# Scheduling of the three SSM state scans against the weight matmuls: interleaving order and pacing offset

A Trainium2 kernel in Tile, reviewed for correctness before it was run.

## The reference

~~~python
import math
import jax, jax.numpy as jnp
from jax import lax
import numpy as np
D_MODEL = 1024
BATCH = 1
SEQ = 512
DEPTH = 1
DEC_BATCH = 8
DEC_SEQ = 1
PAST_LEN = 2048
PAGE_SIZE = 128
SSM_WIDTH = D_MODEL
SSM_GROUP = 16
SSM_GROUPS = SSM_WIDTH // SSM_GROUP
SSM_STATE = 64
SSM_CHUNK = 128
DT_MIN = 0.001
DT_MAX = 0.1
HEAD_DIM = 64
HEADS_PER_GROUP = 4
DIL_WINDOWS = (128, 512, 2048)
DIL_RATES = (1, 4, 16)
N_DIL_GROUPS = 3
ATTN_HEADS = N_DIL_GROUPS * HEADS_PER_GROUP
ATTN_WIDTH = ATTN_HEADS * HEAD_DIM
SLOT_WIDTH = HEADS_PER_GROUP * HEAD_DIM
Q_BLOCK = 128
ALIBI_MAX_EXP = 8.0
D_FF = 2816
RMS_EPS = 1e-6
IN_WIDTH = SSM_WIDTH + 3 * ATTN_WIDTH + 2 * D_MODEL
kernel_name = "hybrid_s5_dilated_attn_macaron_step"
F32 = jnp.float32
def _rmsnorm(x, w):
    x32 = x.astype(F32)
    y = x32 * lax.rsqrt(jnp.mean(x32 * x32, axis=-1, keepdims=True) + RMS_EPS)
    return (y * w.astype(F32)).astype(x.dtype)
def _swiglu(h, w_gate, w_up, w_down):
    return (jax.nn.silu(h @ w_gate) * (h @ w_up)) @ w_down
def _cmul(ar, ai, br, bi):
    return ar * br - ai * bi, ar * bi + ai * br
def _scan_op(e1, e2):
    a1r, a1i, b1r, b1i = e1
    a2r, a2i, b2r, b2i = e2
    ar, ai = _cmul(a2r, a2i, a1r, a1i)
    br, bi = _cmul(a2r, a2i, b1r, b1i)
    return ar, ai, br + b2r, bi + b2i
def _s5_discretise(lambda_re, lambda_im, b_re, b_im, log_dt):
    lr = jnp.minimum(lambda_re.astype(F32), -1e-4)
    li = lambda_im.astype(F32)
    dt = jnp.exp(log_dt.astype(F32))[:, None]
    mag = jnp.exp(lr * dt)
    abar_re = mag * jnp.cos(li * dt)
    abar_im = mag * jnp.sin(li * dt)
    nr = abar_re - 1.0
    ni = abar_im
    den = lr * lr + li * li
    fr = (nr * lr + ni * li) / den
    fi = (ni * lr - nr * li) / den
    bbar_re, bbar_im = _cmul(fr[..., None], fi[..., None], b_re.astype(F32), b_im.astype(F32))
    return abar_re, abar_im, bbar_re, bbar_im
def _s5_scan(u, h0_re, h0_im, abar_re, abar_im, bbar_re, bbar_im, c_re, c_im):
    bt, length = u.shape[:2]
    chunk = SSM_CHUNK if length % SSM_CHUNK == 0 else length
    n_chunks = length // chunk
    uc = u.reshape(bt, n_chunks, chunk, SSM_GROUPS, SSM_GROUP).swapaxes(0, 1)
    a_shape = (bt, chunk, SSM_GROUPS, SSM_STATE)
    ar = jnp.broadcast_to(abar_re, a_shape)
    ai = jnp.broadcast_to(abar_im, a_shape)
    c_re32 = c_re.astype(F32)
    c_im32 = c_im.astype(F32)
    def step(carry, u_blk):
        hr, hi = carry
        br = jnp.einsum('btgc,gpc->btgp', u_blk, bbar_re)
        bi = jnp.einsum('btgc,gpc->btgp', u_blk, bbar_im)
        pr, pi, sr, si = lax.associative_scan(_scan_op, (ar, ai, br, bi), axis=1)
        xr = pr * hr[:, None] - pi * hi[:, None] + sr
        xi = pr * hi[:, None] + pi * hr[:, None] + si
        y = jnp.einsum('btgp,gkp->btgk', xr, c_re32) - jnp.einsum('btgp,gkp->btgk', xi, c_im32)
        return (xr[:, -1], xi[:, -1]), y
    (hr, hi), ys = lax.scan(step, (h0_re, h0_im), uc)
    return ys.swapaxes(0, 1).reshape(bt, length, SSM_WIDTH), hr, hi
def _dilated_attention(q, kv, q_pos, window, dilation, slopes):
    dist = jnp.arange(window // dilation + 1, dtype=jnp.int32) * dilation
    penalty = slopes[:, None] * dist.astype(F32)[None, :]
    def attend(q_blk, pos_blk):
        idx = pos_blk[:, None] - dist[None, :]
        valid = idx >= 0
        kv_g = jnp.take(kv, jnp.maximum(idx, 0), axis=1)
        s = jnp.einsum('bqhd,bqkhd->bhqk', q_blk, kv_g[:, :, :, 0], preferred_element_type=F32)
        s = s - penalty[None, :, None, :]
        s = jnp.where(valid[None, None], s, -jnp.inf)
        m = jnp.max(s, axis=-1, keepdims=True)
        p = jnp.exp(s - m)
        den = jnp.sum(p, axis=-1, keepdims=True)
        o = jnp.einsum('bhqk,bqkhd->bqhd', (p / den).astype(kv.dtype), kv_g[:, :, :, 1])
        lse = (m + jnp.log(den))[..., 0].transpose(0, 2, 1)
        return o, lse
    bt, lq = q.shape[:2]
    if lq % Q_BLOCK == 0 and lq > Q_BLOCK:
        nb = lq // Q_BLOCK
        qb = q.reshape(bt, nb, Q_BLOCK, HEADS_PER_GROUP, HEAD_DIM).swapaxes(0, 1)
        pb = q_pos.reshape(nb, Q_BLOCK)
        o, lse = lax.map(lambda a: attend(a[0], a[1]), (qb, pb))
        o = o.swapaxes(0, 1).reshape(bt, lq, HEADS_PER_GROUP, HEAD_DIM)
        lse = lse.swapaxes(0, 1).reshape(bt, lq, HEADS_PER_GROUP)
        return o, lse
    return attend(q, q_pos)
def _layer(x, h0_re, h0_im, kv_past, keep_rows, p, slopes):
    bt, length = x.shape[:2]
    x = x + 0.5 * _swiglu(_rmsnorm(x, p['ffn1_norm']), p['ffn1_w_gate'], p['ffn1_w_up'], p['ffn1_w_down'])
    h = _rmsnorm(x, p['mix_norm'])
    z = h @ p['w_in']
    cuts = [SSM_WIDTH, SSM_WIDTH + ATTN_WIDTH, SSM_WIDTH + 2 * ATTN_WIDTH,
            SSM_WIDTH + 3 * ATTN_WIDTH, SSM_WIDTH + 3 * ATTN_WIDTH + D_MODEL]
    u_a, q, k, v, g_a, g_b = jnp.split(z, cuts, axis=-1)
    abar_re, abar_im, bbar_re, bbar_im = _s5_discretise(
        p['ssm_lambda_re'], p['ssm_lambda_im'], p['ssm_b_re'], p['ssm_b_im'], p['ssm_log_dt'])
    u32 = u_a.astype(F32)
    y_ssm, hr, hi = _s5_scan(u32, h0_re.astype(F32), h0_im.astype(F32),
                             abar_re, abar_im, bbar_re, bbar_im, p['ssm_c_re'], p['ssm_c_im'])
    y_ssm = jax.nn.gelu(y_ssm + p['ssm_d'].astype(F32) * u32).astype(x.dtype)
    y_a = y_ssm * jax.nn.sigmoid(y_ssm @ p['w_glu'])
    hs = (bt, length, N_DIL_GROUPS, HEADS_PER_GROUP, HEAD_DIM)
    q = _rmsnorm(q.reshape(hs), p['q_gain']) * (HEAD_DIM ** -0.5)
    k = _rmsnorm(k.reshape(hs), p['k_gain'])
    kv_new = jnp.stack([k, v.reshape(hs)], axis=3)
    outs, lses, new_kv = [], [], []
    for g in range(N_DIL_GROUPS):
        kv_g = kv_new[:, :, g]
        if kv_past is None:
            kv_all = kv_g
            offset = 0
        else:
            kv_all = jnp.concatenate([kv_past[g].astype(kv_g.dtype), kv_g], axis=1)
            offset = kv_past[g].shape[1]
        pos = offset + jnp.arange(length, dtype=jnp.int32)
        o, lse = _dilated_attention(q[:, :, g], kv_all, pos, DIL_WINDOWS[g], DIL_RATES[g], slopes[g])
        outs.append(o)
        lses.append(lse)
        new_kv.append(kv_all[:, kv_all.shape[1] - keep_rows[g]:])
    mix_w = jax.nn.softmax(jnp.stack(lses, axis=0), axis=0)
    o_b = jnp.sum(mix_w[..., None] * jnp.stack(outs, axis=0).astype(F32), axis=0)
    o_b = o_b.astype(x.dtype).reshape(bt, length, SLOT_WIDTH)
    merged = jax.nn.sigmoid(g_a) * (y_a @ p['w_proj_a']) + jax.nn.sigmoid(g_b) * (o_b @ p['w_proj_b'])
    x = x + merged @ p['w_out']
    x = x + 0.5 * _swiglu(_rmsnorm(x, p['ffn2_norm']), p['ffn2_w_gate'], p['ffn2_w_up'], p['ffn2_w_down'])
    return x, hr.astype(h0_re.dtype), hi.astype(h0_im.dtype), new_kv
def setup_inputs(seed: int = 0) -> dict:
    key = jax.random.key(seed)
    ks = iter(jax.random.split(key, 40))
    nrm = lambda shape, s: jax.random.normal(next(ks), shape, F32) * s
    L = DEPTH
    inp = {}
    inp['x_prompt'] = nrm((BATCH, SEQ, D_MODEL), 1.0)
    inp['x_sample'] = nrm((DEC_BATCH, DEC_SEQ, D_MODEL), 1.0)
    inp['state_ssm_re'] = nrm((L, DEC_BATCH, SSM_GROUPS, SSM_STATE), 0.5)
    inp['state_ssm_im'] = nrm((L, DEC_BATCH, SSM_GROUPS, SSM_STATE), 0.5)
    for w in DIL_WINDOWS:
        inp['cache_kv_w%d' % w] = nrm((L, DEC_BATCH, min(w, PAST_LEN), 2, HEADS_PER_GROUP, HEAD_DIM), 1.0)
    inp['ffn1_norm'] = 1.0 + nrm((L, D_MODEL), 0.02)
    inp['ffn1_w_gate'] = nrm((L, D_MODEL, D_FF), D_MODEL ** -0.5)
    inp['ffn1_w_up'] = nrm((L, D_MODEL, D_FF), D_MODEL ** -0.5)
    inp['ffn1_w_down'] = nrm((L, D_FF, D_MODEL), D_FF ** -0.5)
    inp['mix_norm'] = 1.0 + nrm((L, D_MODEL), 0.02)
    inp['w_in'] = nrm((L, D_MODEL, IN_WIDTH), D_MODEL ** -0.5)
    inp['ssm_lambda_re'] = -0.5 + nrm((L, SSM_GROUPS, SSM_STATE), 0.01)
    inp['ssm_lambda_im'] = jnp.pi * jnp.arange(SSM_STATE, dtype=F32) + nrm((L, SSM_GROUPS, SSM_STATE), 0.01)
    inp['ssm_b_re'] = nrm((L, SSM_GROUPS, SSM_STATE, SSM_GROUP), (2 * SSM_GROUP) ** -0.5)
    inp['ssm_b_im'] = nrm((L, SSM_GROUPS, SSM_STATE, SSM_GROUP), (2 * SSM_GROUP) ** -0.5)
    inp['ssm_c_re'] = nrm((L, SSM_GROUPS, SSM_GROUP, SSM_STATE), SSM_STATE ** -0.5)
    inp['ssm_c_im'] = nrm((L, SSM_GROUPS, SSM_GROUP, SSM_STATE), SSM_STATE ** -0.5)
    inp['ssm_d'] = nrm((L, SSM_WIDTH), 1.0)
    inp['ssm_log_dt'] = jax.random.uniform(next(ks), (L, SSM_GROUPS), F32,
                                           minval=math.log(DT_MIN), maxval=math.log(DT_MAX))
    inp['w_glu'] = nrm((L, SSM_WIDTH, SSM_WIDTH), SSM_WIDTH ** -0.5)
    inp['q_gain'] = 1.0 + nrm((L, HEAD_DIM), 0.02)
    inp['k_gain'] = 1.0 + nrm((L, HEAD_DIM), 0.02)
    inp['w_proj_a'] = nrm((L, SSM_WIDTH, D_MODEL), SSM_WIDTH ** -0.5)
    inp['w_proj_b'] = nrm((L, SLOT_WIDTH, D_MODEL), SLOT_WIDTH ** -0.5)
    inp['w_out'] = nrm((L, D_MODEL, D_MODEL), D_MODEL ** -0.5)
    inp['ffn2_norm'] = 1.0 + nrm((L, D_MODEL), 0.02)
    inp['ffn2_w_gate'] = nrm((L, D_MODEL, D_FF), D_MODEL ** -0.5)
    inp['ffn2_w_up'] = nrm((L, D_MODEL, D_FF), D_MODEL ** -0.5)
    inp['ffn2_w_down'] = nrm((L, D_FF, D_MODEL), D_FF ** -0.5)
    return inp
def reference(x_prompt, x_sample, state_ssm_re, state_ssm_im, cache_kv_w128, cache_kv_w512, cache_kv_w2048,
              ffn1_norm, ffn1_w_gate, ffn1_w_up, ffn1_w_down, mix_norm, w_in,
              ssm_lambda_re, ssm_lambda_im, ssm_b_re, ssm_b_im, ssm_c_re, ssm_c_im, ssm_d, ssm_log_dt,
              w_glu, q_gain, k_gain, w_proj_a, w_proj_b, w_out,
              ffn2_norm, ffn2_w_gate, ffn2_w_up, ffn2_w_down):
    slopes = jnp.exp2(-ALIBI_MAX_EXP * jnp.arange(1, ATTN_HEADS + 1, dtype=F32) / ATTN_HEADS)
    slopes = slopes.reshape(N_DIL_GROUPS, HEADS_PER_GROUP)
    yp, ys = x_prompt, x_sample
    p_re, p_im, s_re, s_im = [], [], [], []
    p_kv = [[], [], []]
    s_kv = [[], [], []]
    for l in range(DEPTH):
        p = dict(ffn1_norm=ffn1_norm[l], ffn1_w_gate=ffn1_w_gate[l], ffn1_w_up=ffn1_w_up[l],
                 ffn1_w_down=ffn1_w_down[l], mix_norm=mix_norm[l], w_in=w_in[l],
                 ssm_lambda_re=ssm_lambda_re[l], ssm_lambda_im=ssm_lambda_im[l],
                 ssm_b_re=ssm_b_re[l], ssm_b_im=ssm_b_im[l], ssm_c_re=ssm_c_re[l], ssm_c_im=ssm_c_im[l],
                 ssm_d=ssm_d[l], ssm_log_dt=ssm_log_dt[l], w_glu=w_glu[l], q_gain=q_gain[l], k_gain=k_gain[l],
                 w_proj_a=w_proj_a[l], w_proj_b=w_proj_b[l], w_out=w_out[l],
                 ffn2_norm=ffn2_norm[l], ffn2_w_gate=ffn2_w_gate[l], ffn2_w_up=ffn2_w_up[l],
                 ffn2_w_down=ffn2_w_down[l])
        h0 = jnp.zeros((yp.shape[0], SSM_GROUPS, SSM_STATE), yp.dtype)
        keep_p = tuple(min(w, yp.shape[1]) for w in DIL_WINDOWS)
        yp, hr, hi, kvp = _layer(yp, h0, h0, None, keep_p, p, slopes)
        past = (cache_kv_w128[l], cache_kv_w512[l], cache_kv_w2048[l])
        keep_s = tuple(c.shape[1] for c in past)
        ys, sr, si, kvs = _layer(ys, state_ssm_re[l], state_ssm_im[l], past, keep_s, p, slopes)
        p_re.append(hr)
        p_im.append(hi)
        s_re.append(sr)
        s_im.append(si)
        for g in range(N_DIL_GROUPS):
            p_kv[g].append(kvp[g])
            s_kv[g].append(kvs[g])
    return (yp, ys,
            jnp.stack(p_re), jnp.stack(p_im),
            jnp.stack(p_kv[0]), jnp.stack(p_kv[1]), jnp.stack(p_kv[2]),
            jnp.stack(s_re), jnp.stack(s_im),
            jnp.stack(s_kv[0]), jnp.stack(s_kv[1]), jnp.stack(s_kv[2]))
_drawn_inputs = setup_inputs
def setup_inputs(seed=0):
    import zlib
    import numpy as np
    out = dict(_drawn_inputs(seed))
    spreads = {}
    factors = {'ffn1_norm': 6.572,
     'mix_norm': 7.622,
     'ssm_lambda_re': 56.425,
     'q_gain': 40.858,
     'k_gain': 15.216,
     'ffn2_norm': 21.535,
     'ssm_c_re': 5.072,
     'ssm_c_im': 4.885}
    for name, (base, spread) in spreads.items():
        noise = np.random.default_rng([zlib.crc32(name.encode()), seed]).standard_normal(out[name].shape)
        drawn = base * np.exp(spread * noise) if base else spread * noise
        out[name] = __import__('jax').numpy.asarray(drawn.astype(out[name].dtype))
    for name, factor in factors.items():
        out[name] = (out[name] * factor).astype(out[name].dtype)
    return out
~~~

## The kernel before

This version read memory that it had not written, or went out of bounds:

~~~text
RuntimeError: Attempt to read data for sbuf tensor XS0_4788 (id: 289) accessed memory that's potentially conflicting with
  - bri_1369 (line 437, 
~~~

Parts that the change does not touch are left out, as marked.

~~~python
import math
from contextlib import ExitStack
import numpy as np
import concourse.bass as bass
import concourse.tile as tile
from concourse import mybir
from concourse.masks import make_identity
F32 = mybir.dt.float32
F32R = mybir.dt.float32r
I32 = mybir.dt.int32
AF = mybir.ActivationFunctionType
ALU = mybir.AluOpType
AX = mybir.AxisListType
PSUM = bass.MemoryType.PSUM
DRAM = bass.MemoryType.DRAM
D = 1024
DFF = 2816
NT = 520
H = 260
QW = 130
KB = 8
FB = 22
PARTS = ((0, 8), (8, 15), (15, 22))
NP = 32
CW = 144
NC = 136
LENS = (128, 512, 2048)
DILS = (1, 4, 16)
EPS = 1e-6
MAGIC = 12582912.0
WARM = 2
FIRST = (8, 0, 9, 1, 2, 10, 3, 11, 4, 5, 12, 6, 7)
K1 = 5
EARLY = 2
ENTER = 3
RB = 7
GROUPS = (16, 8, 8)
SC = 2.3
SG = 2.3
LV = (14, 14, 15, 15, 17, 18, 19, 20)
NB = (15, 15, 16, 16, 17, 17, 18, 18, 19, 19, 20, 20, 21)
AT = (22, 23, 24, 24, 25, 25, 26, 27, 27, 28, 28, 29, 30, 30, 31, 32, 32, 33, 35)
KS = (27, 28, 28, 29, 29, 30, 31, 31)
SM = (32, 32, 36, 38, 38)
YB = (25, 25, 26, 26, 27, 28, 29, 30)
NL = 6
KV = 8
GA = 3
WIN_ORDER = (8, 9, *range(8), *range(10, 42))
WR, WS, AHEAD = 2, 6, 3
def build(tc, A):
    nc = tc.nc
    V, S, G, T = nc.vector, nc.scalar, nc.gpsimd, nc.tensor
# ... lines 54 to 57 left out
    def pool(stack, name, bufs=1, space=None):
        kw = {} if space is None else {"space": space}
        return stack.enter_context(tc.tile_pool(name=name, bufs=bufs, **kw))
# ... lines 61 to 66 left out
    uD = dp.tile([KB, 128, 4, CW], F32, name="uD")
    xD = dp.tile([KB, 128, NT], F32, name="xD")
    gD = dp.tile([16, 128, NT], F32, name="gD")
    pD = dp.tile([128, NP, 2, 64], F32, name="pD")
    qD = dp.tile([128, NP, 3, 64], F32, name="qD")
    kD = dp.tile([D, 112], F32, name="kD")
    yD = dp.tile([NP, 2, 16, 4, NC], F32, name="yD")
    qkD = dp.tile([8, 1536], F32, name="qkD")
    vD = dp.tile([8, 768], F32, name="vD")
    tD = dp.tile([2, 512, 8], F32, name="tD")
    rD = dp.tile([3, NT], F32, name="rD")
    hD = dp.tile([24, NT], F32, name="hD")
    wD = dp.tile([4, 1024], F32, name="wD")
    snD = dp.tile([8, 12], F32, name="snD")
    pnD = dp.tile([32, 3], F32, name="pnD")
    state = {"big": None}
    def col(name, shape, ap):
        t = cp.tile(shape, F32, name=name)
# ... lines 85 to 99 left out
    def behind(t):
        pace = tp.tile([1, 2], F32, name="pace", tag="pace", bufs=2)
# ... lines 102 to 134 left out
    raws = Ring([wp.tile([128, 1024], F32, name=f"wr{i}") for i in range(WR)])
    whs = Ring([wp.tile([128, 512], F32R, name=f"wh{i}") for i in range(WS)])
    wls = Ring([wp.tile([128, 512], F32R, name=f"wl{i}") for i in range(WS)])
# ... lines 138 to 158 left out
    def wnext():
        while len(ahead) < AHEAD:
            n = len(ahead)
            wfetch()
# ... lines 163 to 165 left out
    def bigs(stack, name, n):
        p = pool(stack, name, space=PSUM)
        return Ring([p.tile([128, 2, 512], F32, name=f"{name}{i}") for i in range(n)])
# ... lines 169 to 190 left out
    def tmp(tag, bufs=2):
        return tp.tile([128, NT], F32, name="t_" + tag, tag=tag, bufs=bufs)
# ... lines 193 to 200 left out
    class Norm:
# ... lines 202 to 205 left out
        def add(self, x, squares=True):
            m = len(self.xs)
            w = wn[:, self.wi * KB + m:self.wi * KB + m + 1]
            xh = xp.tile([128, NT], F32R, name="xh", tag="xh", bufs=KB)
            xl = xp.tile([128, NT], F32R, name="xl", tag="xl", bufs=KB)
# ... lines 211 to 215 left out
        def add_square(self, x):
            if not self.sq:
                self.acc = tp.tile([128, NT], F32, name="acc", tag="acc", bufs=1)
# ... lines 219 to 224 left out
        def finish(self, mark=lambda i: None, urgent=False):
            self.Q = tp.tile([128, QW], F32, name="Rq", tag="Rq", bufs=1)
            ps = s1p.tile([128, 512], F32, name="s1")
# ... lines 228 to 232 left out
            R = tp.tile([128, NT], F32, name="R", tag="R", bufs=1)
# ... lines 234 to 238 left out
            for hf in range(2):
                ps = s1p.tile([128, 512], F32, name="s1")
# ... lines 241 to 245 left out
    def split(pool_, th, tl, src, bufs, scale=None):
        h = pool_.tile([128, NT], F32R, name=th, tag=th, bufs=bufs)
        l = pool_.tile([128, NT], F32R, name=tl, tag=tl, bufs=bufs)
# ... lines 249 to 300 left out
    ones = cp.tile([128, 32], F32, name="ones")
    V.memset(ones, 1.0)
    ps = s1p.tile([128, 512], F32, name="s1")
# ... lines 304 to 306 left out
    X = [pf.tile([128, NT], F32, name="x", tag="x", bufs=KB) for m in range(KB)]
# ... lines 308 to 314 left out
    ident = cp.tile([128, 128], F32, name="ident")
# ... lines 316 to 330 left out
    def ssm_build():
        t32 = lambda name: sb.tile([128, NP], F32, name=name)
# ... lines 333 to 338 left out
        bre, bim, cre, cim = (sb.tile([128, NP, 16], F32, name=n) for n in ("bre", "bim", "cre", "cim"))
        for t, n in ((bre, "b_re"), (bim, "b_im"), (cre, "c_re"), (cim, "c_im")):
            dma(t, A[n].rearrange("p (a b) -> p a b", b=16))
        zer = sb.tile([16, 48], F32, name="zer")
        G.memset(zer, 0.0)
        later(kD.rearrange("(a c) f -> c a f", c=16)[:, :, 0:48], zer.unsqueeze(1).broadcast_to([16, 64, 48]))
        dsk = sb.tile([128, KB], F32, name="dsk")
        dma(dsk, A["dskip"])
        eye = sb.tile([128, 16], F32, name="eye")
# ... lines 348 to 391 left out
        wq = [sb.tile([128, NP, 5], F32, name=n) for n in ("wqr", "wqi")]
# ... lines 393 to 435 left out
        yield
        brr, bri = (sb.tile([128, NP, 16], F32, name=n) for n in ("brr", "bri"))
        t1 = sb.tile([128, 640], F32, name="st1")
        t2 = sb.tile([128, 640], F32, name="st2")
        v3 = lambda t: t[:, 0:512].rearrange("p (a b) -> p a b", b=16)
        bc = lambda t: t.unsqueeze(2).broadcast_to([128, NP, 16])
        cmul(brr, bri, bc(fr), bc(fi), bre, bim, v3(t1), v3(t2))
        yield
        pb = [sb.tile([128, 8, 4, 16], F32, name=n) for n in ("pbr", "pbi")]
        qb = [sb.tile([128, 8, 5, 16], F32, name=n) for n in ("qbr", "qbi")]
        bb2 = [sb.tile([128, 8, 2, 16], F32, name=n) for n in ("bpr", "bpi")]
        for t in bb2:
            G.memset(t, 0.0)
        for qt in range(4):
            pr = slice(qt * 8, qt * 8 + 8)
            t1v = t1[:, 0:512].rearrange("p (a s c) -> p a s c", s=4, c=16)
            t2v = t2[:, 0:512].rearrange("p (a s c) -> p a s c", s=4, c=16)
            def wrev(t):
                w = t[:, pr, 0:4]
                r = bass.AP(tensor=w.tensor, offset=w.offset + 3, ap=[list(w.ap[0]), list(w.ap[1]), [-1, 4], [0, 16]])
                return r
            bb = lambda t: t[:, pr].unsqueeze(2).broadcast_to([128, 8, 4, 16])
            for o, (x0, x1), op in ((pb[0], (brr, bri), ALU.subtract), (pb[1], (bri, brr), ALU.add)):
                V.tensor_tensor(t1v, wrev(wq[0]), bb(x0), ALU.mult)
                V.tensor_tensor(t2v, wrev(wq[1]), bb(x1), ALU.mult)
                V.tensor_tensor(o, t1v, t2v, op)
                yield
            for ri in range(2):
                ps = s1p.tile([128, 512], F32, name="s1")
                for j in range(4):
                    T.transpose(ps[:, j * 128:(j + 1) * 128], pb[ri][:, j * 2:j * 2 + 2].rearrange("p a s c -> p (a s c)"), ident)
                st = sb.tile([128, 512], F32, name="pst", bufs=2)
                S.activation(st, ps, AF.Copy)
                for a in range(2):
                    for g2 in range(2):
                        r = slice(g2 * 64, g2 * 64 + 64)
                        put(pD[r, qt * 8 + a:qt * 8 + 8:2, ri], st[a * 64:a * 64 + 64].rearrange("p (a b) -> p a b", b=128)[:, :, r])
                yield
            t1v = t1[:, 0:640].rearrange("p (a s c) -> p a s c", s=5, c=16)
            t2v = t2[:, 0:640].rearrange("p (a s c) -> p a s c", s=5, c=16)
            cb = lambda t: t[:, pr].unsqueeze(2).broadcast_to([128, 8, 5, 16])
            wb = lambda t: t[:, pr].unsqueeze(3).broadcast_to([128, 8, 5, 16])
            for o, (x0, x1), op in ((qb[0], (cre, cim), ALU.subtract), (qb[1], (cim, cre), ALU.add)):
                V.tensor_tensor(t1v, wb(wq[0]), cb(x0), ALU.mult)
                V.tensor_tensor(t2v, wb(wq[1]), cb(x1), ALU.mult)
                if op == ALU.add:
                    V.tensor_scalar(t1[:, 0:640], t1[:, 0:640], -1.0, None, op0=ALU.mult)
                    op = ALU.subtract
                V.tensor_tensor(o, t1v, t2v, op)
                yield
            for ri in range(2):
                dma(qD[:, pr, ri], qb[ri].rearrange("p a s c -> p a (s c)")[:, :, 16:80])
                for g2 in range(2):
                    r = slice(g2 * 64, g2 * 64 + 64)
                    S.activation(bb2[ri][r, :, g2], (brr, bri)[ri][r, pr], AF.Copy)
            for u in range(2):
                ps = s1p.tile([128, 512], F32, name="s1")
                for ri in range(2):
                    for j in range(4):
                        T.matmul(ps[j * 32:j * 32 + 32, 0:64], lhsT=bb2[ri][:, u * 4 + j].rearrange("p h c -> p (h c)"),
                                 rhs=qb[ri][:, u * 4 + j, 0:4].rearrange("p s c -> p (s c)"), start=ri == 0, stop=ri == 1)
                ks = sb.tile([128, 64], F32, name="ks", bufs=2)
                S.activation(ks, ps[:, 0:64], AF.Copy)
                m = qt * 2 + u
                V.scalar_tensor_tensor(ks[:, 0:16], eye, dsk[:, m:m + 1], ks[:, 0:16], op0=ALU.mult, op1=ALU.add)
                dma(kD[m * 128:(m + 1) * 128, 48:112], ks)
            yield
        kv_ = kD.rearrange("(a h c) f -> c a h f", h=2, c=16)
        for g2 in range(2):
            for s in range(4):
                r0 = g2 * 64 + s * 16
                later(qD[r0:r0 + 16, :, 2], kv_[:, :, g2, (3 - s) * 16:(3 - s) * 16 + 64])
        yield
    W4, W32 = ([cp.tile([128, 2, NP], F32, name=f"{n}{i}") for i in range(2)] for n in ("W4", "W32"))
    A1 = cp.tile([128, 2, NP], F32, name="A1")
    building = ssm_build()
    def fill1():
        next(building, None)
    hold = {}
    def last1(m, c, x):
        if m == 0:
            hold["n"] = Norm(1)
        x = X[m]
        dma(xD[m], x)
        hold["n"].add(x)
    ffn(pf, n1.xs, R1, X, last1, fill1, first)
    for _ in building:
        pass
    ffn1.close()
    mid = ExitStack()
    bigB = ExitStack()
    state["big"] = bigs(bigB, "bigB", 2)
    sps = ExitStack()
    sp = pool(sps, "sp", bufs=2, space=PSUM)
    qkp = pool(mid, "qkp")
    atp = pool(mid, "atp")
    n2 = hold["n"]
    R2 = n2.finish(urgent=True)
    sel = atp.tile([128, 46], F32, name="sel")
    dma(sel, A["sel"])
    ss = sp.tile([128, 512], F32, name="sb", tag="sb")
    qk = []
    def qk_block(b, between=None):
        ps = big()
        mm(ps, wnext(), n2.xs, between=between)
        t = qkp.tile([128, NT], F32, name="qk", tag="qk", bufs=12)
        S.activation(two(t), pv(ps), AF.Copy)
        qk.append(t)
        sq = tmp("sq")
        S.activation(sq, t, AF.Square)
        for q in range(4):
            T.matmul(ss[q * 32:q * 32 + 24, 0:QW], lhsT=sel[:, 22 - 2 * b:46 - 2 * b], rhs=sq[:, q * QW:(q + 1) * QW],
                     start=b == 0, stop=b == 11)
    qk_block(0)
    qk_block(1)
    ssm = ExitStack()
    smp = pool(ssm, "smp")
    starts = [sum(GROUPS[:h]) for h in range(3)]
    XS = [smp.tile([128, 2, n, 160], F32, name=f"XS{h}") for h, n in enumerate(GROUPS)]
    for ri, n in enumerate(("x0_re", "x0_im")):
        for h in range(3):
            dma(XS[h][:, ri, :, 0:8], A[n].rearrange("p (a b) -> p a b", b=8)[:, starts[h]:starts[h] + GROUPS[h]])
    for h in range(3):
        V.memset(XS[h][:, :, :, 8:9], 0.0)
    def place(p):
        h = max(i for i in range(3) if starts[i] <= p)
        return XS[h], p - starts[h]
    def uload(u):
        t = smp.tile([128, 4, CW], F32, name="ut", tag="ut", bufs=2)
        later(t, uD[u])
        return t
    mts = Ring([smp.tile([128, 12, 128], F32, name=f"mt{i}") for i in range(3)])
    for t in mts.tiles:
        G.memset(t[0:64, :, 64:128], 0.0)
        G.memset(t[64:128, :, 0:64], 0.0)
    def mload(ap, u, q):
        n = ap.shape[2]
        t = mts.next()
        for g2 in range(2):
            r = slice(g2 * 64, g2 * 64 + 64)
            q(t[r, 0:4 * n, r], ap[r, u * 4:u * 4 + 4].rearrange("p a n c -> p (a n) c"))
        return t
    def bank():
        return s1p.tile([128, 512], F32, name="s1")[:, 0:3 * NC].rearrange("p (a b) -> p a b", b=NC)
    def entry():
        for u in range(NP // 4):
            ut, mp = uload(u), mload(pD, u, put)
            for a in range(4):
                p = u * 4 + a
                ps = bank()
                for ri in range(2):
                    mark(T.matmul(ps[:, ri], lhsT=mp[:, a * 2 + ri], rhs=ut[:, a, 8:CW], start=True, stop=True))
                X, i = place(p)
                S.activation(X[:, :, i, 24:160], ps[:, 0:2], AF.Copy)
                yield
    entering = entry()
    def scan(h, E, tags):
        X, n, pr = XS[h], GROUPS[h], slice(starts[h], starts[h] + GROUPS[h])
        sums, u1, u2 = (t[:, 0:32 * n].rearrange("p (r a b) -> p r a b", r=2, b=16) for t in tags)
        def swap(x):
            return bass.AP(tensor=x.tensor, offset=x.offset + x.ap[1][0],
                           ap=[list(x.ap[0]), [-x.ap[1][0], 2]] + [list(d) for d in x.ap[2:]])
        def advance(out, W, x, add):
            w = [c[:, :, pr] for c in W]
            if len(x.shape) == 3:
                t1, t2 = u1[:, :, :, 0], u2[:, :, :, 0]
            else:
                w = [c.unsqueeze(3).broadcast_to([128, 2, n, 16]) for c in w]
                t1, t2 = u1, u2
            E.tensor_tensor(t1, w[0], x, ALU.mult)
            E.tensor_tensor(t2, w[1], swap(x), ALU.mult)
            E.tensor_tensor(t1, t1, t2, ALU.add)
            E.tensor_tensor(out, add, t1, ALU.add)
        def at(j):
            return X[:, :, :, 8 + 16 * j:24 + 16 * j]
        for j in range(1, 8):
            advance(sums if j < 7 else at(8), W4, sums if j > 1 else at(1), at(1 + j))
            yield
        for b in range(16):
            out = X[:, :, :, 9 + b] if b < 15 else X[:, :, :, 151]
            advance(out, W32, X[:, :, :, 8 + b], X[:, :, :, 136 + b])
            if b % 2:
                yield
        for j in range(7):
            advance(at(j + 1), W4, at(j), at(j + 1))
            yield
        x0 = [X[:, ri, :, 0:8] for ri in range(2)]
        xn = [X[:, ri, :, 152:160] for ri in range(2)]
        t = u1.rearrange("p r a b -> p (r a b)")[:, 0:8 * n].rearrange("p (a b) -> p a b", b=8)
        ab = lambda ri: A1[:, ri, pr].unsqueeze(2).broadcast_to([128, n, 8])
        for o, a, b, op in ((0, 0, 0, ALU.add), (0, 1, 1, ALU.subtract), (1, 0, 1, ALU.add), (1, 1, 0, ALU.add)):
            E.tensor_tensor(t, ab(a), x0[b], ALU.mult)
            E.tensor_tensor(xn[o], xn[o], t, op)
        yield
    def states():
        for h in range(3):
            for ri in range(2):
                dma(A["ostate"][ri][:, starts[h]:starts[h] + GROUPS[h]], XS[h][:, ri, :, 151:160])
    def scans():
        lo, hi = (scan(h, V, [tmp("G"), tmp("S"), tmp("T")]) for h in (0, 2))
        for order in ((lo,) * 7, (lo, hi) * 8, (lo, hi) * 7 + (hi,), (lo,), (hi,) * 8):
            for x in order:
                next(x, None)
                yield
    OB = atp.tile([128, 2, 2, 512], F32, name="OB")
    dist = atp.tile([128, 512], F32, name="dist")
    room = OB.rearrange("p a l t -> p (a l t)")
    scanning_too = scan(1, G, [room[:, 1792:2048], dist[:, 0:256], dist[:, 256:512]])
    scanning = scans()
    paced = {"n": 0, "s": 0, "g": 0}
    side = []
    def pace(n=1):
        paced["n"] += n
        while paced["s"] < paced["n"] * SC:
            next(scanning, None)
            paced["s"] += 1
        while paced["g"] < (paced["n"] - 3) * SG:
            next(scanning_too, None)
            paced["g"] += 1
        for at, it in side:
            while at and at[0] <= paced["n"]:
                at.pop(0)
                next(it)
    def leave():
        for u in range(NP // 4):
            mt, ut, ps = mload(qD, u, later), uload(u), big()
            X, p0 = place(u * 4)
            for a in range(4):
                p = p0 + a
                out = ps[:, a // 2, a % 2 * NC:(a % 2 + 1) * NC]
                mark(T.matmul(out, lhsT=mt[:, a * 3], rhs=X[:, 0, p, 0:NC], start=True, stop=False))
                mark(T.matmul(out, lhsT=mt[:, a * 3 + 1], rhs=X[:, 1, p, 0:NC], start=False, stop=False))
                mark(T.matmul(out, lhsT=mt[:, a * 3 + 2], rhs=ut[:, a, 0:NC], start=False, stop=True))
            for x in range(2):
                o, r = X[:, 0, p0 + 2 * x:p0 + 2 * x + 2, 0:NC], ps[:, x, 0:2 * NC].rearrange("p (a b) -> p a b", b=NC)
                S.activation(o[:, :, 8:NC].rearrange("p a (b j) -> p a b j", j=8),
                             r[:, :, 8:NC].rearrange("p a (j b) -> p a b j", j=8), AF.Copy)
            S.activation(X[:, 0, p0:p0 + 4, 0:8].rearrange("p (x a) b -> p x a b", x=2),
                         ps[:, :, 0:2 * NC].rearrange("p x (a b) -> p x a b", b=NC)[:, :, :, 0:8], AF.Copy)
            if u % 2 == 1:
                p = u * 4 - 4
                for g2 in range(2):
                    for t in range(4):
                        r0 = g2 * 64 + t * 16
                        later(yD[p:p + 8, g2, :, t].rearrange("a k j -> k a j"), X[r0:r0 + 16, 0, p0 - 4:p0 + 4, 0:NC])
            yield
    leaving = leave()
    side.append((list(LV), leaving))
    us = Ring([atp.tile([128, 576], F32, name="us", tag="p", bufs=2).rearrange("p (s t) -> p s t", t=CW) for _ in range(2)])
    for t in us.tiles:
        G.memset(t, 0.0)
    for m in range(KB):
        ps = big()
        mm(ps, wnext(), n2.xs, cut=256, between=entering if m > ENTER else None)
        u = us.next()
        for sg in range(4):
            V.tensor_tensor(u[:, sg, 8:NC].rearrange("p (j b) -> p b j", j=8),
                            *(x.rearrange("p (b j) -> p b j", j=8) for x in
                              (ps[:, sg // 2, sg % 2 * 128:sg % 2 * 128 + 128], R2[:, sg * 128:sg * 128 + 128])), ALU.mult)
        for o in (u[:, 0, 0:8], u[:, 3, NC:CW]):
            V.tensor_tensor(o, ps[:, 1, 256:264], R2[:, 512:520], ALU.mult)
        for s in range(4):
            o = uD[m]
            later(bass.AP(tensor=o.tensor, offset=o.offset + s * 16 * 4 * CW, ap=[[64 * 4 * CW, 2], [CW, 64], [1, CW]]), u[:, s])
        if m > 5:
            pace()
    Rt = atp.tile([128, 8], F32, name="Rt")
    def columns():
        for r in range(4):
            dma(Rt[r * 32:r * 32 + 32, 0:4], rD[1, r * 128:r * 128 + 128].rearrange("(i a) -> a i", a=32))
        dma(Rt[:, 4:8], rD[1, 0:512].rearrange("(r n) -> n r", r=4))
    for b in range(2, 12):
        qk_block(b, entering)
        if b == RB:
            columns()
        pace()
    nq = atp.tile([128, 576], F32, name="nq", tag="p", bufs=2)
    rv, rt, rq, rs = (nq[:, i * QW:(i + 1) * QW] for i in range(4))
    V.memset(rv, 1.0)
    for q in range(4):
        r = slice(q * 32, q * 32 + 24)
        V.scalar_tensor_tensor(rv[r], ss[r, 0:QW], 1.0 / 64, n2.Q[r], op0=ALU.mult, op1=ALU.mult)
    V.tensor_tensor(rv, rv, n2.Q, ALU.mult)
    V.tensor_scalar(rv, rv, EPS, None, op0=ALU.add)
    rsqrt(rs, rv, rt, rq)
    V.tensor_tensor(rs, rs, n2.Q, ALU.mult)
    for q in range(4):
        dma(hD[:, q * QW:(q + 1) * QW], rs[q * 32:q * 32 + 24])
    def tiles(t):
        return t.rearrange("p (i r a) -> p r i a", r=4, a=32)
    def mixed(t, r):
        return t.rearrange("p (r i a) -> p r i a", r=r, a=32)
    hole = {"t": room[:, 0:NT]}
    norms = [room[:, (1 + i) * NT:(2 + i) * NT] for i in range(2)]
    last = [room[:, 3 * NT:3 * NT + 96], room[:, 3 * NT + 96:3 * NT + 144]]
    def spread(b):
        for x in range(2):
            later(norms[b % 2][x * 64:x * 64 + 64], hD[2 * b + x:2 * b + x + 1].broadcast_to([64, NT]))
    def normalise(b):
        t, o, n, gain = qk[b], qk[b], norms[b % 2], gains[:, b // 6:b // 6 + 1]
        def scaled(x, y, z):
            V.scalar_tensor_tensor(x, y, gain, z, op0=ALU.mult, op1=ALU.mult)
        if b % 6 > 1:
            scaled(o[:, 0:512], n[:, 0:512], t[:, 0:512])
        else:
            o, hole["t"] = hole["t"], t
            qk[b] = o
            if b < 6:
                y, z = (x[:, 0:512].rearrange("p (r n) -> p r n", r=4) for x in (n, t))
                scaled(o[:, 0:512].rearrange("p (n r) -> p r n", r=4), y, z)
            else:
                for r in range(4):
                    scaled(tiles(o[:, 0:512])[:, r], *(mixed(x[:, 0:512], 4)[:, r] for x in (n, t)))
        scaled(last[0][:, b::12], n[:, 512:NT], t[:, 512:NT])
        if b < 10:
            spread(b + 2)
        if b >= 6:
            later(A["okT"][b - 6], qk[b][:, 0:512])
    def gate(i):
        ps = big()
        mm(ps, wnext(), n2.xs)
        t = tmp("sq")
        S.activation(two(t), pv(ps), AF.Copy)
        put(gD[i], t)
    def tokens(x):
        n = 96 - 48 * x
        pt = s1p.tile([128, 512], F32, name="s1")
        T.transpose(pt[0:n, 0:128], last[x], ident)
        o = atp.tile([128, 576], F32, name="tok", tag="p", bufs=2)[0:n, 0:128]
        S.activation(o, pt[0:n, 0:128], AF.Copy)
        later((qkD, vD)[x].rearrange("s (b f) -> (s b) f", f=128), o)
        for g in range(3):
            later(A[f"okv{g}"][:, LENS[g] - 1, x * 256:(x + 1) * 256], sampled[1 + x][:, g * 256:(g + 1) * 256])
    sampled = qkD[:, 0:768], qkD[:, 768:1536], vD
    def normal():
        for b in range(2):
            spread(b)
        for b in range(12):
            normalise(b)
            if b == 7:
                S.activation(hole["t"][:, 0:512], qk[0][:, 0:512], AF.Copy)
                qk[0] = hole["t"]
            yield
        tokens(0)
        yield
    side.append((list(NB), normal()))
    vt = atp.tile([128, 4, 768], F32, name="vt")
    for b in range(6):
        ps = big()
        mm(ps, wnext(), n2.xs, cut=256 if b < 2 else H)
        v = tmp("sq")
        if b < 2:
            for hf in range(2):
                S.activation(tiles(v[:, 0:512])[:, hf * 2:hf * 2 + 2], mixed(ps[:, hf, 0:256], 2), AF.Copy)
            S.activation(v[:, 512:520], ps[:, 1, 256:264], AF.Copy)
        else:
            S.activation(two(v), pv(ps), AF.Copy)
        pt = s1p.tile([128, 512], F32, name="s1")
        for r in range(4):
            T.transpose(pt[:, r * 128:(r + 1) * 128], v[:, r * 128:(r + 1) * 128], ident)
        for r in range(4):
            x = r if b < 2 else r + 4
            S.activation(vt[:, r, b * 128:(b + 1) * 128], pt[:, r * 128:(r + 1) * 128], AF.Copy, scale=Rt[:, x:x + 1])
        V.tensor_tensor(last[1][:, b::6], v[:, 512:520], R2[:, 512:520], ALU.mult)
        if b == 5:
            tokens(1)
        pace()
    later(A["ovt"].rearrange("r p f -> p r f"), vt)
    dma(dist, A["dist"])
    own, oth = (atp.tile([128, 2, 16, 2], F32, name=n) for n in ("own", "oth"))
    ob = []
    def attention(r):
        qc = slice(r * 128, (r + 1) * 128)
        lo = 0 if r else 128
        for hp in range(2):
            pair = [sp.tile([128, 512], F32, name="sb", tag="sb") for _ in range(2)]
            for g in range(3):
                for h2 in range(2):
                    pr = slice(h2 * 64, h2 * 64 + 64)
                    q, k = qk[g * 2 + hp], qk[6 + g * 2 + hp]
                    if g == 0:
                        o, kc = pair[h2][:, lo:256], slice(r * 128 - 128 + lo, r * 128 + 128)
                    else:
                        o, kc = pair[h2][:, 128 + g * 128:256 + g * 128], qc
                    T.matmul(o, lhsT=q[pr, qc], rhs=k[pr, kc], start=True, stop=True)
            pTs = []
            for h2 in range(2):
                h = hp * 2 + h2
                slope = -(2.0 ** (-8.0 * (h + 1) / 12))
                p = atp.tile([128, 576], F32, name="p", tag="p", bufs=2)[:, 0:512]
                V.scalar_tensor_tensor(p[:, lo:512], dist[:, lo:512], slope, pair[h2][:, lo:512], op0=ALU.mult, op1=ALU.add)
                st = own[:, :, r * 4 + h]
                if lo:
                    for l in range(2):
                        V.tensor_reduce(st[:, l, 0:1], p[:, (256 if l else lo):256 + l * 256], AX.X, ALU.max, negate=True)
                else:
                    V.tensor_reduce(st[:, :, 0], p.rearrange("p (l k) -> p l k", l=2), AX.X, ALU.max, negate=True)
                for l in range(2):
                    x = p[:, (256 if l else lo):256 + l * 256]
                    S.activation(x, x, AF.Exp, bias=st[:, l, 0:1], accum_out=st[:, l, 1:2])
                j0 = lo // 128
                pT = atp.tile([128, 4, 128], F32, name="pT", tag="pT", bufs=2)
                pt = s1p.tile([128, 512], F32, name="s1")
                for j in range(j0, 4):
                    T.transpose(pt[:, j * 128:(j + 1) * 128], p[:, j * 128:(j + 1) * 128], ident)
                S.activation(pT[:, j0:4], pt[:, lo:512].rearrange("p (a b) -> p a b", b=128), AF.Copy)
                pTs.append(pT)
                if h2:
                    po = s1p.tile([128, 512], F32, name="s1")
                    for j in range(j0, 4):
                        l, kt = j // 2, r if j > 1 else r - 1 + j
                        for x in range(2):
                            c = (j - 1 if l else 0) * 256 + (hp * 2 + x) * 64
                            T.matmul(po[x * 64:x * 64 + 64, l * 128:l * 128 + 128], lhsT=vt[:, kt, c:c + 64], rhs=pTs[x][:, j],
# ... lines 850 to 861 left out
    def combine():
        w = atp.tile([128, 3, 2, 16], F32, name="w")
# ... lines 864 to 873 left out
        pt = s1p.tile([128, 512], F32, name="s1")
        T.transpose(pt[0:32, 0:128], x, ident)
        wt = atp.tile([128, 576], F32, name="wt", tag="p", bufs=2)[0:32, 0:128]
        S.activation(wt, pt[0:32, 0:128], AF.Copy)
        later(wD.rearrange("h (a n) -> (h a) n", n=128), wt)
        W = vt.rearrange("p r f -> p (r f)")[:, 0:2048].rearrange("p (a f) -> p a f", a=2)
# ... lines 880 to 882 left out
        for hp in range(2):
            t = atp.tile([128, 576], F32, name="ob", tag="p", bufs=2)[:, 0:NT]
# ... lines 885 to 910 left out
    sc = atp.tile([128, 3, 8, 4], F32, name="sc")
# ... lines 912 to 918 left out
    def scores():
        for b in range(8):
            kt, qb = (sap.tile([128, 768], F32, name="kvt", tag="kvt", bufs=KV) for _ in range(2))
# ... lines 922 to 926 left out
    def samples():
        pk = sap.tile([128, 3, 32], F32, name="pk")
        sbias = sap.tile([32, 384], F32, name="sbias")
        dma(sbias, A["sbias"])
        s8 = sap.tile([8, 12], F32, name="s8")
        q8, k8, v8 = (sap.tile([128, 768], F32, name="kvt", tag="kvt", bufs=KV)[0:8] for _ in range(3))
        for i, t in enumerate((q8, k8, v8)):
            later(t, sampled[i])
        L = sap.tile([32, 388], F32, name="L")
        st = sap.tile([32, 4], F32, name="sst")
# ... lines 937 to 941 left out
        def value():
            b = len(ahead_v)
            if b < 8:
                ahead_v.append(sap.tile([128, 768], F32, name="kvt", tag="kvt", bufs=KV))
# ... lines 946 to 949 left out
        pt = s1p.tile([128, 512], F32, name="s1")
# ... lines 951 to 958 left out
        pt = s1p.tile([128, 512], F32, name="s1")
# ... lines 960 to 962 left out
        pn = sap.tile([8, 12], F32, name="pn")
# ... lines 964 to 966 left out
        o8 = sap.tile([8, 256], F32, name="o8")
        V.tensor_tensor(o8, v8[:, 0:256], v8[:, 256:512], ALU.add)
        V.tensor_tensor(o8, o8, v8[:, 512:768], ALU.add)
        oS = sap.tile([128, 768], F32, name="kvt", tag="kvt", bufs=KV)
        for x in range(2):
            po = sp.tile([128, 512], F32, name="sb", tag="sb")
# ... lines 973 to 980 left out
        own8 = sap.tile([128, 2, 8], F32, name="own8")
        pt = s1p.tile([128, 512], F32, name="s1")
# ... lines 983 to 985 left out
        pt = s1p.tile([128, 512], F32, name="s1")
# ... lines 987 to 994 left out
    def outputs():
        while len(ys) < KB:
            y_block(len(ys))
            yield
# ... lines 999 to 1033 left out
    def gated(m):
        g = []
        for i in (m, 8 + m):
            t = obp.tile([128, NT], F32, name="gt", tag="gt", bufs=2 * GA)
# ... lines 1038 to 1069 left out
    X = []
    for m in range(KB):
        x = pf.tile([128, NT], F32, name="x", tag="x", bufs=KB)
# ... lines 1073 to 1140 left out
OUTS = {
# ... lines 1142 to 1159 left out
def kernel(**inputs):
# ... lines 1161 to 1164 left out
    aps = {n: nc.dram_tensor("in_" + n, a.shape, mybir.dt.from_np(a.dtype), kind="ExternalInput").ap() for n, a in arrays.items()}
    for n, s in OUTS.items():
        aps[n] = nc.dram_tensor("out_" + n, s, F32, kind="ExternalOutput").ap()
# ... lines 1168 to 1172 left out
~~~

## The change

The state scans run as generators, and `pace()` advances them while the projection matmuls run. The change starts the vector-engine scans one pace unit later and gives the first group eleven steps alone before the third group joins. Each scan then begins only after `entry()` has filled its group's `XS` tile. The two groups still receive 23 steps each, in a shorter total order.

~~~diff
--- before.py
+++ after.py
@@ -632,9 +632,9 @@
             for ri in range(2):
                 dma(A["ostate"][ri][:, starts[h]:starts[h] + GROUPS[h]], XS[h][:, ri, :, 151:160])
     def scans():
         lo, hi = (scan(h, V, [tmp("G"), tmp("S"), tmp("T")]) for h in (0, 2))
-        for order in ((lo,) * 7, (lo, hi) * 8, (lo, hi) * 7 + (hi,), (lo,), (hi,) * 8):
+        for order in ((lo,) * 11, (lo, hi) * 12, (hi,) * 11):
             for x in order:
                 next(x, None)
                 yield
     OB = atp.tile([128, 2, 2, 512], F32, name="OB")
@@ -645,9 +645,9 @@
     paced = {"n": 0, "s": 0, "g": 0}
     side = []
     def pace(n=1):
         paced["n"] += n
-        while paced["s"] < paced["n"] * SC:
+        while paced["s"] < (paced["n"] - 1) * SC:
             next(scanning, None)
             paced["s"] += 1
         while paced["g"] < (paced["n"] - 3) * SG:
             next(scanning_too, None)
~~~

## The check

The check is the build for the chip, then a run in the instruction-level simulator with its race detector on. The run must end, and the outputs must be finite and agree with the reference within bounds. The ways it can end:

A. it passes
B. a data race: two accesses to the same memory (SBUF, PSUM or DRAM) that nothing orders, a PSUM bank conflict among them
C. a semaphore race: a wait that different increments can meet, or an increment or clear that is not ordered with a wait and can change what the wait sees
D. deadlock or hang: instructions wait on each other for ever, whether the build finds the cycle, the simulator stops, or the run times out
E. NaN or inf turns up in an output or on the way
F. wrong values: finite, but they differ from the reference by more than the check allows
G. a read of memory that was never written or still holds another tile's data, or an access out of bounds
H. the build refuses the kernel: no space, an operand or instruction that the hardware rules do not allow, or a check of the builder such as low-precision accumulation
I. the chip stops the program with an error

## The review, before the run

**Start of the scans against `entry()` (the earlier failure).** `entry()` yields once per pair. XS0 holds pairs 0–15, XS1 16–23 and XS2 24–31. The first scan step reads `at(1)` and `at(2)` over all pairs of its group.

The body of `mm` is not shown. Four `between` steps per block is the natural reading, because it explains the old failure: 12 pairs were written when the scan of XS0 began after m=6. With four:
- The new guard `(paced["n"] - 1) * SC` gives 0 steps at n=1 and 3 at n=2. By n=2, m=4..7 have written 16 pairs, so XS0 is complete.
- The GpSimd scan starts at n=4, with 24 pairs written. XS1 is complete.
- The first `hi` step is step 13. The counts are 12 at n=6 and 14 at n=7, so it runs at n=7. All 32 pairs were written by b=5.

These starts are closed, though with no slack for XS0 and XS1.

**Step totals.** `scan` yields 7 + 8 + 7 + 1 = 23 times. The new order gives `lo` 11+12 and `hi` 12+11. Both totals are right.

**End of the scans against `leave()`.** `leave` for u=0..3 reads XS0 columns `0:NC` (0–135). It then overwrites the real plane: `o = X[:, 0, ..., 0:NC]`, and columns 0:8 in the last activation. Both must follow the whole scan of the group, but only the numbers in `LV` and the step rate order them. The framework preserves the traced order; it cannot repair it.

The value of n is fully visible: m=6,7 give 1,2; b=2..11 give 3..12; the v blocks give 13..18. `LV` starts `14, 14, 15, 15`.
- n=14: s reaches ceil(13·2.3) = 30. `lo` has 11 + 10 = 21 steps: phase one (7), phase two (8) and j=0..5 of phase three. The step `advance(at(7), W4, at(6), at(7))` has not run. `pace` then runs `leave` for u=0 and u=1, whose matmuls read columns 120–135 holding only the local entry term, without the carried state. One eighth of the prompt positions get a wrong SSM output for eight pairs.
- n=15: s = 33 and `lo` has 22 steps. u=2 and u=3 now see a finished `at(7)`, but the final sample update has not run.
- n=16: s = 35, so `lo` runs step 23. It reads `x0 = X[:, ri, :, 0:8]`, whose real plane `leave` has already replaced with y for all 16 pairs. Both components of `xn` use `x0[0]`, so the sample states in `ostate` are wrong for half the pairs.

`hi` looks late too. If pacing continues by ones, n=19 gives s=42, so `hi` has 19 steps when u=6 leaves. Its step 23 comes at n=21, after u=7 at n=20. The old order also failed this requirement (`lo` had 20 steps at n=14), but its run stopped earlier. The new offset costs about two steps at each n.

The error is not small: the decay over four steps is well above zero for groups with small dt, and y is unrelated to x0.

**Uninitialised columns.** Columns 9–23 are written in phase two, which is complete for `lo` before n=14. Columns 0:8 come by DMA, 8 by memset and 24:160 from `entry`. `leave` therefore reads written, finite data, so neither a NaN nor an unwritten read should appear there.

**Scratch.** `tmp("G")`, `tmp("S")` and `tmp("T")` have two buffers each, one per vector scan. They need at most 512 of 520 columns. Safe.

**GpSimd scan.** It works in `room[:, 1792:2048]` and `dist`. The `norms` and `last` views end at column 1704. It finishes at n=13, before `dma(dist, ...)` and before u=4 at n=17. Safe.

**Races, PSUM, build rules.** The change adds no instruction, tile or bank use. Conflicting accesses on the same `XS` tile are tracked and ordered as traced. When `smp` closes is not shown, so a late `hi` step touching a closed pool remains a small risk.

**Least trust:** `LV` against the scan counts, at n=14 to 16.

Chances: A 6%, B 2%, C 1%, D 3%, E 2%, F 74%, G 9%, H 2%, I 1%.

Forecast: F.

## The result

The version gave wrong values.

~~~text
output 0 (1, 512, 1024): relative error 1.153e-02 (under 2e-2 is asked for); farthest at (0, 442, 932): -111.81343078613281 for -84.79840850830078
output 1 (8, 1, 1024): relative error 1.544e-05 (under 2e-2 is asked for); farthest at (1, 0, 923): -151.43389892578125 for -151.45704650878906
output 2 (1, 1, 64, 64): relative error 1.056e-06 (under 2e-2 is asked for); farthest at (0, 0, 22, 1): -0.44908225536346436 for -0.44908180832862854
output 3 (1, 1, 64, 64): relative error 1.068e-06 (under 2e-2 is asked for); farthest at (0, 0, 35, 22): 0.13834647834300995 for 0.13834603130817413
output 4 (1, 1, 128, 2, 4, 64): relative error 9.822e-07 (under 2e-2 is asked for); farthest at (0, 0, 58, 0, 0, 54): -13.8651704788208 for -13.865097045898438
output 5 (1, 1, 512, 2, 4, 64): relative error 9.834e-07 (under 2e-2 is asked for); farthest at (0, 0, 106, 0, 0, 49): 24.9970760345459 for 24.997148513793945
output 6 (1, 1, 512, 2, 4, 64): relative error 9.892e-07 (under 2e-2 is asked for); farthest at (0, 0, 56, 0, 3, 36): -17.46426010131836 for -17.46432876586914
output 7 (1, 8, 64, 64): relative error 7.188e+00 (under 2e-2 is asked for); farthest at (0, 6, 13, 0): -54.65141296386719 for -0.14255617558956146
output 8 (1, 8, 64, 64): relative error 2.423e+00 (under 2e-2 is asked for); farthest at (0, 6, 60, 11): 20.45413589477539 for -0.17839667201042175
output 9 (1, 8, 128, 2, 4, 64): relative error 7.123e-07 (under 2e-2 is asked for); farthest at (0, 7, 127, 0, 2, 22): 3.9345545768737793 for 3.9344968795776367
output 10 (1, 8, 512, 2, 4, 64): relative error 4.762e-07 (under 2e-2 is asked for); farthest at (0, 7, 511, 0, 1, 6): -34.2425651550293 for -34.24263000488281
output 11 (1, 8, 2048, 2, 4, 64): relative error 2.468e-07 (under 2e-2 is asked for); farthest at (0, 0, 2047, 0, 2, 2): -16.705106735229492 for -16.70515251159668
~~~

## The repair

A later version passed the same check. Against the failing version:

~~~diff
--- before.py
+++ after.py
@@ -29,21 +29,21 @@
 EPS = 1e-6
 MAGIC = 12582912.0
 WARM = 2
 FIRST = (8, 0, 9, 1, 2, 10, 3, 11, 4, 5, 12, 6, 7)
 K1 = 5
 EARLY = 2
 ENTER = 3
 RB = 7
 GROUPS = (16, 8, 8)
-SC = 2.3
+SC = 3.0
 SG = 2.3
-LV = (14, 14, 15, 15, 17, 18, 19, 20)
+LV = (14, 14, 15, 15, 16, 16, 18, 18)
 NB = (15, 15, 16, 16, 17, 17, 18, 18, 19, 19, 20, 20, 21)
 AT = (22, 23, 24, 24, 25, 25, 26, 27, 27, 28, 28, 29, 30, 30, 31, 32, 32, 33, 35)
 KS = (27, 28, 28, 29, 29, 30, 31, 31)
 SM = (32, 32, 36, 38, 38)
 YB = (25, 25, 26, 26, 27, 28, 29, 30)
 NL = 6
 KV = 8
 GA = 3
 WIN_ORDER = (8, 9, *range(8), *range(10, 42))
~~~

## Why

**The requirement.** `leave()` reads columns `0:NC` (0 to 135) of a finished group. It then writes the readout y over the real plane of the same tile, through `X[:, 0, p0 + 2 * x:p0 + 2 * x + 2, 0:NC]` (bound to `o`) and `X[:, 0, p0:p0 + 4, 0:8]`. The last of the 23 steps in `scan` still needs `x0 = [X[:, ri, :, 0:8] for ri in range(2)]`. So every scan of a group must have ended before that group leaves. Nothing enforces this: `LV`, `SC`, `SG`, the offsets in `pace` and the order in `scans()` settle it by numbers. Tracked dependencies keep the traced order, which was the wrong order.

**XS0.** The scan count reached is the smallest s not below `(n - 1) * 2.3`.

| n | s | `lo` steps | leaves |
|---|---|---|---|
| 14 | 30 | 21 | u=0, 1 |
| 15 | 33 | 22 | u=2, 3 |
| 16 | 35 | 23 | none |

Step 23 at n=16 therefore finds y in `X[:, 0, :, 0:8]` for all 16 pairs. Both `xn[0]` and `xn[1]` use `x0[0]`, so both planes of the sample state are wrong.

**XS2.** If n keeps rising by one after 18, `hi` has 19 steps when u=6 leaves at n=19 and 21 when u=7 leaves at n=20. Step 23 comes at n=21. XS1 is sound: its scan ends at n=13 and u=4 leaves at n=17.

**The message.** Outputs 7 and 8, the sample states, are off by 7.188e+00 and 2.423e+00. Their farthest elements are groups 13 and 60. With two neighbouring groups to a pair, as `kD.rearrange("(a h c) f -> c a h f", h=2, c=16)` lays them out, these are pairs 6 and 30: one in XS0, one in XS2. Outputs 2 and 3 are right because column 151 is written by the loop `for b in range(16)`, which ends before any leave of its group, and lies outside `0:NC`. Output 1 is right because its y comes from columns 0:8 before anything replaced them.

Output 0 is disturbed as well, at 1.153e-02, but stays under the bound. If columns are residue-major (position = 4n + r, with n here the block number), position 442 is block 110, with j=6. The unfinished `at(7)` of XS0 affects only j=7, so this element points to u=6, which left with `at(5)` to `at(7)` unfinished. In addition, the two `hi` steps at n=20 write `at(5)` and `at(6)`, which by then hold the y of u=6. That y is stored to `yD` only on the u=7 trip. The evidence does not separate the two effects.

**The repair.** `SC = 3.0` is the cure.
- `lo` reaches step 23 at s=34, and n=13 gives s=36, one unit before u=0.
- `hi` ends at s=46, and n=17 gives 48.
- With four `entry()` steps per block, the first `hi` step (s=13, at n=6) still comes after all 32 pairs are written.

The new `LV` is not needed for correctness by this count. The old list with `SC = 3.0` would also leave each group after its scan (not run). The new `LV` with 2.3 would still fail at n=14 (not run). It moves u=4 to 7 to earlier trips, and 16 and 18 remain after the scans. The requirement is met rather than silenced, but still only by constants.

**Not settled.** The body of `mm`, the `pace` calls after n=18 and the host's mapping of `ostate` are left out.

## On a chip

Yes. The program itself overwrites the old state before the last scan step reads it, and correct synchronisation preserves that order, so a chip would return the same wrong sample states without any error. This rests on the code; no chip run is shown.

## The review in hindsight

The forecast was right. The deciding step was to tabulate the scan count against `LV` at n=14, 15 and 16, and to notice that step 23 "reads `x0 = X[:, ri, :, 0:8]`, whose real plane `leave` has already replaced with y for all 16 pairs". Outputs 7 and 8, the sample states, are wrong, as that predicts.

Two points were weaker. "The error is not small" was also applied to the missing carry in the prompt outputs, without an estimate. Output 0 came out at 1.153e-02 and would have passed on its own, so only the sample states fail the check.

The late `hi` scan was noted but not followed to its effects. Its step 23 spoils the sample states of XS2 too, so by the counts 24 of 32 pairs are affected, not half. Its steps at n=20 also write into the y of u=6 before the u=7 trip stores it; `if u % 2 == 1:` with `X[r0:r0 + 16, 0, p0 - 4:p0 + 4, 0:NC]` shows this.

## What to carry to other kernels

When a producer and a consumer that works in place are interleaved by pacing constants, tabulate the producer's step count at every trip on which the consumer runs, and require the last producer step, not only the bulk of it, to come first. Moving a start later to cure an early read can move the end later too, so recheck the other end against its schedule. Dependency tracking keeps the order in which the code issues the accesses; it does not notice that this order is wrong. Look for late reads of original values that the consumer overwrites, such as an initial state used in the final step.
